# A change to a kernel

A Trainium2 kernel in Tile for eight cores. Each change is traced through the code before it is run; then its result is given, and at the end why.

## The inputs

From the reference program:

~~~python
D_MODEL = 1024
BATCH = 1
SEQ = 256
DEPTH = 1
DEC_BATCH = 1
DEC_SEQ = 4096
PAST_LEN = 512
GRID_W = 64
CHUNK = 128
ROWS_PER_CHUNK = CHUNK // GRID_W
D_MIX = D_MODEL
D_A = D_MIX // 2
D_B = D_MIX - D_A
HEAD_A = 64
H_A = D_A // HEAD_A
H_B = 8
HEAD_B = D_B // H_B
LORA_W = 64
LORA_A = 64
D_IN = 3 * D_A + D_A + 2 * LORA_W + 2 * LORA_A + 3 * D_B
NORM_EPS = 1e-6
GN_EPS = 6.4e-4
DECAY_OFFSET = 0.5
L2_EPS = 1e-12
kernel_name = 'bidir_rwkv7_chunk_gmlp_hybrid_step'
_drawn_inputs = setup_float32
def setup_float32(seed: int = 0) -> dict:
    key = jax.random.key(0)
    ks = jax.random.split(key, 32)
    f32 = jnp.float32
    nrm = lambda k, shape, s: s * jax.random.normal(k, shape, f32)
    st_shape = (DEC_BATCH, DEPTH, H_A, HEAD_A, HEAD_A)
    return {
        'x_prompt': nrm(ks[0], (BATCH, SEQ, D_MODEL), 1.0),
        'x_sample': nrm(ks[1], (DEC_BATCH, DEC_SEQ, D_MODEL), 1.0),
        'c': nrm(ks[2], (DEC_BATCH, D_MODEL), 1.0),
        'state_fwd': nrm(ks[3], st_shape, 1.0),
        'state_bwd': nrm(ks[4], st_shape, 1.0),
        'c_ctx': nrm(ks[5], (D_MODEL,), 1.0),
        'ln_pre': 1.0 + nrm(ks[6], (DEPTH, D_MODEL), 0.05),
        'ln_post': 1.0 + nrm(ks[7], (DEPTH, D_MODEL), 0.05),
        'w_mod': nrm(ks[8], (DEPTH, D_MODEL, 3 * D_MODEL), 0.5 * D_MODEL ** -0.5),
        'b_mod': nrm(ks[9], (DEPTH, 3 * D_MODEL), 0.02),
        'w_in': nrm(ks[10], (DEPTH, D_MODEL, D_IN), D_MODEL ** -0.5),
        'ts_mu': 0.25 + nrm(ks[11], (DEPTH, 2, 3 * D_A), 0.1),
        'w0': nrm(ks[12], (DEPTH, 2, D_A), 0.5),
        'w_up': nrm(ks[13], (DEPTH, 2, LORA_W, D_A), 0.5 * LORA_W ** -0.5),
        'a0': nrm(ks[14], (DEPTH, 2, D_A), 0.2),
        'a_up': nrm(ks[15], (DEPTH, 2, LORA_A, D_A), 0.5 * LORA_A ** -0.5),
        'k_k': 0.85 + nrm(ks[16], (DEPTH, 2, D_A), 0.05),
        'k_a': 1.0 + nrm(ks[17], (DEPTH, 2, D_A), 0.05),
        'r_k': nrm(ks[18], (DEPTH, 2, H_A, HEAD_A), 0.1),
        'gn_w': 1.0 + nrm(ks[19], (DEPTH, D_A), 0.05),
        'gn_b': nrm(ks[20], (DEPTH, D_A), 0.02),
        'sgu_ln_g': 1.0 + nrm(ks[21], (DEPTH, D_B), 0.05),
        'sgu_ln_b': nrm(ks[22], (DEPTH, D_B), 0.02),
        'w_s': nrm(ks[23], (DEPTH, H_B, CHUNK, CHUNK), CHUNK ** -0.5),
        'b_s': 1.0 + nrm(ks[24], (DEPTH, H_B, CHUNK), 0.1),
        'w_out': nrm(ks[25], (DEPTH, D_MIX, D_MODEL), D_MIX ** -0.5),
    }
def setup_float32(seed=0):
    import zlib
    import numpy as np
    out = dict(_drawn_inputs(seed))
    spreads = {}
    factors = {'state_fwd': 8.0,
     'state_bwd': 8.0,
     'ln_post': 3.847,
     'gn_w': 7.265,
     'gn_b': 40.31,
     'sgu_ln_g': 6.514,
     'sgu_ln_b': 36.21,
     'b_s': 3.208,
     'r_k': 3.412}
    for name, (base, spread) in spreads.items():
        noise = np.random.default_rng([zlib.crc32(name.encode()), seed]).standard_normal(out[name].shape)
        drawn = base * np.exp(spread * noise) if base else spread * noise
        out[name] = __import__('jax').numpy.asarray(drawn.astype(out[name].dtype))
    for name, factor in factors.items():
        out[name] = (out[name] * factor).astype(out[name].dtype)
    return out
def setup_inputs():
    return {k: jnp.asarray(v).astype(jnp.bfloat16) for k, v in setup_float32(0).items()}
~~~

## The kernel

This version passes the check below. Parts that the changes do not touch are left out, as marked.

~~~python
import math
import numpy as np
import ml_dtypes
import concourse.bass as bass
import concourse.tile as tile
from concourse import mybir
from concourse.kernels.custom_comms.mesh import tile_mesh_allgather_device
BF = mybir.dt.bfloat16
F32 = mybir.dt.float32
ACT = mybir.ActivationFunctionType
ALU = mybir.AluOpType
EG = [list(range(8))]
L = 546
PO = 514
NC = 9
CK = 64
CDEC = math.exp(-0.5)
def input_shard_spec():
    m = ("core_a", "core_b", "hbm")
    return {"w_mod": (None, None, m), "b_mod": (None, m)}
def _consts():
    P = np.arange(128)
    t = P % 64
    cols = {}
    arrs = []
    off = 0
    def add(name, a):
        nonlocal off
        a = np.asarray(a, np.float32).reshape(128, -1)
        cols[name] = (off, a.shape[1])
        arrs.append(a)
        off += a.shape[1]
    add("ident", np.eye(128))
    c = np.arange(64)
    add("i64", (t[:, None] == c[None, :]))
    lt = (c[None, :] < t[:, None]).astype(np.float32)
    gt = (c[None, :] > t[:, None]).astype(np.float32)
    ge = (c[None, :] >= t[:, None]).astype(np.float32)
    le = (c[None, :] <= t[:, None]).astype(np.float32)
    top = (P < 64)[:, None]
    def vari(a, b):
        return [a, b, np.where(top, a, b)]
    def dbl(a):
        return np.concatenate([a, a], 1)
    add("mN", np.concatenate([dbl(x) for x in vari(-lt, -gt)], 1))
    add("mNT", np.concatenate([dbl(x) for x in vari(-gt, -lt)], 1))
    add("mQ", np.concatenate([dbl(x) for x in vari(ge, le)], 1))
    add("mK", np.concatenate([dbl(x) for x in (-lt, -lt, -gt, -gt, -lt, -gt)], 1))
    blk64 = (P[:, None] // 64 == P[None, :] // 64)
    add("tri", np.concatenate([blk64 & (P[:, None] <= P[None, :]), blk64 & (P[:, None] >= P[None, :])], 1))
    cnt = np.zeros((128, 2, 544))
    tt = np.arange(544)
    cnt[0, 0] = tt % 64 + 1
    cnt[0, 1] = np.where(tt < 512, 64 - tt % 64, 32 - tt % 32)
    add("cnt", cnt)
    add("ones", np.ones((128, 128)))
    blk = (P[:, None] // 64 == P[None, :] // 64).astype(np.float32)
    add("blk", blk)
    add("cen", np.eye(128) - blk / 64)
    sk = np.zeros((128, 8, 16))
    for d in range(2):
        for j in range(4):
            for e in range(2):
                sk[64 * e:64 * e + 64, d * 4 + j, d * 8 + 2 * j + e] = 1
    add("selk", sk)
    sg = np.zeros((128, 4, 8))
    for m in range(4):
        for f in range(2):
            sg[64 * f:64 * f + 64, m, 2 * m + f] = 1 / 64
    add("selg", sg)
    skT = np.zeros((128, 1024))
    for r in range(16):
        skT[r, 64 * r:64 * r + 64] = 1
    add("selkT", skT)
    sgT = np.zeros((128, 512))
    for r in range(8):
        sgT[r, 64 * r:64 * r + 64] = 1
    add("selgT", sgT)
    return np.concatenate(arrs, 1).astype(ml_dtypes.bfloat16), cols
def _flags():
    f = np.ones((8, 4), np.float32)
    f[0, 0] = 0
    f[7, 1] = 0
    f[0, 2] = 0
    f[7, 3] = 0
    return f.astype(ml_dtypes.bfloat16)
def kernel(tc, ins, outs):
    nc = tc.nc
    PE, V, S, G = nc.tensor, nc.vector, nc.scalar, nc.gpsimd
    load = {"a": 0.0, "v": 0.0}
    def ncols(ap):
        n = 1
        for s in ap.shape[1:]:
            n *= s
        return n
    def evac(out, in_, eng=None):
        n = ncols(in_)
        ca, cv = 190 + 0.83 * n, 70 + 1.04 * n
        if eng is None:
            eng = "a" if load["a"] + ca <= load["v"] + cv else "v"
        if eng == "a":
            load["a"] += ca
            return S.copy(out, in_)
        load["v"] += cv
        return V.tensor_copy(out, in_)
    def act(out, in_, func, **kw):
        load["a"] += 200 + 0.83 * ncols(in_)
        return S.activation(out, in_, func, **kw)
    def tt(out, a, b, op=ALU.mult, eng=None, psum=False):
        if eng is G:
            return G.tensor_tensor(out, a, b, op=op)
        load["v"] += 70 + (1.04 if psum else 0.55) * ncols(out)
        return V.tensor_tensor(out, a, b, op=op)
    def mm(out, lhsT, rhs, start=True, stop=True):
        return PE.matmul(out, lhsT, rhs, start=start, stop=stop, skip_group_check=True)
    NOS = mybir.DependencyInfo(mybir.DependencyClass.NoSync, mybir.DependencyReason.DATA)
    def sep(prev):
        w = PE.ldweights(ident[:])
        for p in prev:
            tc.add_manual_dep(w.ins, p.ins.name, NOS, reason="row tiles share a bank")
        return w
    def after(insts, w):
        for p in insts:
            tc.add_manual_dep(p.ins, w.ins.name, NOS, reason="row tiles share a bank")
    xs, xp = ins["x_sample"], ins["x_prompt"]
    w_in, w_out = ins["w_in"], ins["w_out"]
    out_p, out_s, out_f, out_b = outs
    pid = nc.partition_id()
    carr, ccol = _consts()
    ctab = nc.inline_tensor(carr, name="ctab")
    ftab = nc.inline_tensor(_flags(), name="ftab")
    from contextlib import ExitStack
    top = ExitStack()
    pers = top.enter_context(tc.sbuf_pool(name="pers", bufs=1))
    ps = top.enter_context(tc.psum_pool(name="ps", bufs=1))
    def mmt(name="mm"):
        return ps.tile([128, 1024], F32, tag="mm", bufs=4, name=name)
    cst = pers.tile([128, carr.shape[1]], BF, name="cst")
    nc.sync.dma_start(cst[:], ctab[:, :])
    def C(name):
        o, n = ccol[name]
        return cst[:, o:o + n]
    class _I:
        def __getitem__(self, k):
            return C("ident")[k] if k != slice(None) else C("ident")
    ident = _I()
    idn = C("ident")
    i64 = C("i64")
    flg = pers.tile([128, 4], BF, name="flg")
    nc.sync.dma_start(flg[:], ftab[bass.ds(pid, 1), :].to_broadcast([128, 4]))
    epsn = pers.tile([128, 4], F32, name="epsn")
    V.memset(epsn[:, 0:1], 1e-6)
    V.memset(epsn[:, 1:2], 6.4e-4)
    V.memset(epsn[:, 2:3], 1e-12)
    V.memset(epsn[:, 3:4], 4e-6)
    p1 = ExitStack()
    wp = p1.enter_context(tc.sbuf_pool(name="wp", bufs=1))
    hT = wp.tile([128, 8, 548], BF, name="hT")
    eps_ = ExitStack()
    ep = eps_.enter_context(tc.sbuf_pool(name="ep", bufs=1))
    prow = ep.tile([128, 128], BF, name="prow")
    V.memset(prow[:], 0.0)
    R = {}
    nrow = 0
    def ld(name, ap, n):
        nonlocal nrow
        R[name] = nrow
        nc.scalar.dma_start(prow[nrow:nrow + n, :], ap)
        nrow += n
    ld("c", ins["c"].rearrange("o (r p) -> (o r) p", p=128), 8)
    ld("cc", ins["c_ctx"].rearrange("(r p) -> r p", p=128), 8)
    ld("bmod", ins["b_mod"].rearrange("o (r p) -> (o r) p", p=128), 3)
    ld("lnpre", ins["ln_pre"].rearrange("o (r p) -> (o r) p", p=128), 8)
    ld("lnpost", ins["ln_post"].rearrange("o (r p) -> (o r) p", p=128), 8)
    ld("a0", ins["a0"].rearrange("o d (r p) -> (o d r) p", p=128), 8)
    ld("kk", ins["k_k"].rearrange("o d (r p) -> (o d r) p", p=128), 8)
    ld("ka", ins["k_a"].rearrange("o d (r p) -> (o d r) p", p=128), 8)
    ld("rk", ins["r_k"].rearrange("o d (r e) p -> (o d r) (e p)", e=2), 8)
    ld("lng", ins["sgu_ln_g"].rearrange("o (r p) -> (o r) p", p=128), 4)
    for d in range(2):
        ld("mu%d" % d, ins["ts_mu"][:, d, 0:1024].rearrange("o (r p) -> (o r) p", p=128), 8)
    for d in range(2):
        ld("muv%d" % d, ins["ts_mu"][:, d, 1024:1536].rearrange("o (r p) -> (o r) p", p=128), 4)
    ld("gnb", ins["gn_b"].rearrange("o (r p) -> (o r) p", p=128), 4)
    pps = mmt("pps")
    ppsb = pps[:].bitcast(BF)
    PE.transpose(ppsb[:, 0:128], prow[:], idn)
    prm = pers.tile([128, 128], F32, name="prm")
    V.tensor_copy(prm[:], ppsb[:, 0:128])
    def pr(name, i, n=1):
        return prm[:, R[name] + i:R[name] + i + n]
    wm = ep.tile([128, 8, 384], BF, name="wm")
    nc.sync.dma_start(wm[:], ins["w_mod"][0].rearrange("(k p) n -> p k n", p=128))
    thc = ep.tile([128, 16], F32, name="thc")
    S.activation(thc[:], pr("c", 0, 16), ACT.Tanh, scale=0.5)
    sc = ep.tile([128, 8, 2], BF, name="sc")
    V.scalar_tensor_tensor(sc[:].rearrange("p k w -> p w k"), thc[:].rearrange("p (w k) -> p w k", w=2), 1.0,
                           pr("c", 0, 16).rearrange("p (w k) -> p w k", w=2), op0=ALU.add, op1=ALU.mult)
    mps = mmt("mps")
    for j in range(3):
        for k in range(8):
            mm(mps[:, 2 * j:2 * j + 2], wm[:, k, 128 * j:128 * j + 128], sc[:, k, :], start=(k == 0), stop=(k == 7))
    mmine = pers.tile([128, 6], F32, name="mmine")
    for j in range(3):
        V.tensor_scalar(mmine[:, 2 * j:2 * j + 2], mps[:, 2 * j:2 * j + 2], 0.5, pr("bmod", j), op0=ALU.mult, op1=ALU.add)
    mall = pers.tile([128, 8, 6], F32, name="mall")
    tile_mesh_allgather_device(tc, mall[:], mmine[:], "R p f -> S p R f", replica_groups=EG)
    mv = mall[:].rearrange("p r (j w) -> p w (r j)", j=3)
    shift = pers.tile([128, 2, 8], F32, name="shift")
    V.tensor_copy(shift[:], mv[:, :, 0:8])
    asc = pers.tile([128, 2, 8], F32, name="asc")
    V.scalar_tensor_tensor(asc[:], mv[:, :, 8:16], 1.0, pr("lnpre", 0, 8).unsqueeze(1).to_broadcast([128, 2, 8]),
                           op0=ALU.add, op1=ALU.mult)
    gp = pers.tile([128, 2, 8], F32, name="gp")
    tt(gp[:], mv[:, :, 16:24], pr("lnpost", 0, 8).unsqueeze(1).to_broadcast([128, 2, 8]))
    xt = [ep.tile([128, 1024], BF, name="xt%d" % i) for i in range(5)]
    for i in range(4):
        nc.sync.dma_start(xt[i][:], xs[0, bass.ds(pid * 512 + 128 * i, 128), :])
    V.memset(xt[4][:], 0.0)
    nc.sync.dma_start(xt[4][0:32, :], xp[0, bass.ds(pid * 32, 32), :])
    nc.sync.dma_start(xt[4][32:33, :], xp[0, bass.ds((pid * 32 + 255) % 256, 1), :])
    nc.sync.dma_start(xt[4][33:34, :], xp[0, bass.ds((pid * 32 + 32) % 256, 1), :])
    nc.sync.dma_start(xt[4][34:35, :], xs[0, bass.ds((pid * 512 + 4095) % 4096, 1), :])
    nc.sync.dma_start(xt[4][35:36, :], xs[0, bass.ds((pid * 512 + 512) % 4096, 1), :])
    ssq = ep.tile([128, 8], F32, name="ssq")
    xn = []
    for i in range(5):
        junk = ep.tile([128, 1024], BF, tag="junk", bufs=2, name="junk")
        S.activation(junk[:], xt[i][:], ACT.Square, accum_out=ssq[:, i:i + 1])
    rsx = ep.tile([128, 8], F32, name="rsx")
    S.activation(rsx[:, 0:5], ssq[:, 0:5], ACT.Sqrt, scale=1.0 / 1024, bias=epsn[:, 0:1])
    V.reciprocal(rsx[:, 0:5], rsx[:, 0:5])
    for i in range(5):
        t = ep.tile([128, 1024], BF, tag="xn%d" % i, name="xn")
        V.tensor_scalar(t[:], xt[i][:], rsx[:, i:i + 1], None, op0=ALU.mult)
        xn.append(t)
    for k in range(8):
        tp = mmt("tp")
# ... lines 239 to 251 left out
    def wload(name, c0, n):
        t = wp.tile([128, 8, 512], BF, tag="win", bufs=3, name="win")
        nc.sync.dma_start(t[:, :, 0:n], w_in[0, :, c0:c0 + n].rearrange("(k p) n -> p k n", p=128))
        wpieces[name] = t
    def proj(wfn):
        pt = mmt("pj")
        for k in range(8):
            mm(pt[:, 0:512], wfn(k), hT[:, k, 0:512], start=(k == 0), stop=(k == 7))
            mm(pt[:, 512:548], wfn(k), hT[:, k, 512:548], start=(k == 0), stop=(k == 7))
        return pt
    def c1(name, j):
        return lambda k: wpieces[name][:, k, 128 * j:128 * j + 128]
    mu = [[None] * 12 for _ in range(3)]
    muc = wp.tile([128, 3, 12], F32, name="muc")
# ... lines 266 to 270 left out
    def mkdg(base):
        dg = wp.tile([128, 12, 128], BF, tag="dg", bufs=2, name="dg")
        for i in range(12):
            a, b = i % 3, base + i // 3
            G.tensor_scalar(dg[:, i, :], idn, muc[:, a, b:b + 1], 0.0, op0=ALU.mult, op1=ALU.add)
        return dg
    act_p = ExitStack()
    rkvp = act_p.enter_context(tc.sbuf_pool(name="rkvp", bufs=1))
    rT = rkvp.tile([128, 4, L], BF, name="rT")
    kT = rkvp.tile([128, 4, L], BF, name="kT")
    vT = pers.tile([128, 4, L], BF, name="vT")
    def shifted(dst, dg, j, wfn):
        pt = proj(wfn)
        pre = wp.tile([128, 548], BF, tag="pre", bufs=2, name="pre")
        evac(pre[:], pt[:, 0:548])
        st = mmt("st")
        for a, o in ((2, 1), (0, 0), (1, 2)):
            mm(st[:, 0:512], dg[:, 3 * j + a, :], pre[:, o:o + 512], start=(a == 2), stop=(a == 1))
            mm(st[:, 512:546], dg[:, 3 * j + a, :], pre[:, o + 512:o + 546], start=(a == 2), stop=(a == 1))
        evac(dst[:, j, :], st[:, 0:L])
# ... lines 291 to 297 left out
    wup = wp.tile([128, 2, 512], BF, name="wup")
    aup = wp.tile([128, 2, 512], BF, name="aup")
    w0r = wp.tile([128, 2, 512], BF, name="w0r")
# ... lines 301 to 307 left out
    twd = wp.tile([128, L], BF, name="twd")
    act(twd[:], pt[:, 1:547], ACT.Tanh)
    pt = proj(c1("lo", 1))
    adT = wp.tile([128, L], BF, name="adT")
    evac(adT[:], pt[:, 1:547])
    tok = [(128 * i, 128) for i in range(4)] + [(PO, 32)]
    dgr = mkdg(0)
    for j in range(4):
# ... lines 316 to 323 left out
    dps = ExitStack()
    dp = dps.enter_context(tc.sbuf_pool(name="dp", bufs=1))
    sqk = dp.tile([128, 4, L], BF, tag="tha", name="sqk")
    tt(sqk[:], kT[:], kT[:])
    kkp = wp.tile([128, 8], F32, name="kkp")
    V.tensor_tensor(kkp[:], pr("kk", 0, 8), pr("kk", 0, 8), op=ALU.mult)
    k2s = wp.tile([128, 8, 16], BF, name="k2s")
    tt(k2s[:], C("selk").rearrange("p (a b) -> p a b", a=8), kkp[:].unsqueeze(2).to_broadcast([128, 8, 16]))
    kkrow = wp.tile([16, 1024], BF, name="kkrow")
    nc.scalar.dma_start(kkrow[:], ins["k_k"].rearrange("o d n -> o (d n)").to_broadcast([16, 1024]))
    sTk = wp.tile([16, 1024], BF, name="sTk")
# ... lines 335 to 339 left out
    rs16 = wp.tile([16, L], F32, name="rs16")
    act(rs16[:], pt[0:16, 0:L], ACT.Sqrt, bias=epsn[0:16, 2:3])
    V.reciprocal(rs16[:], rs16[:])
    rs16b = wp.tile([16, L], BF, name="rs16b")
    V.tensor_copy(rs16b[:], rs16[:])
    KR = pers.tile([128, 2, 4, 2, 576], BF, name="KR")
    BK = pers.tile([128, 2, 4, 2, 576], BF, name="BK")
    for t in (KR, BK):
        G.memset(t[:, :, :, :, 544:576], 0.0)
    GC = pers.tile([128, 2, 4, NC], F32, name="GC")
    rkd = rkvp.tile([128, 2, 4, L], BF, name="rkd")
    kac = wp.tile([128, 2, 8], F32, name="kac")
    V.tensor_scalar(kac[:, 0, :], pr("ka", 0, 8), 0.5, None, op0=ALU.mult)
    V.tensor_scalar(kac[:, 1, :], pr("ka", 0, 8), -0.5, 1.0, op0=ALU.mult, op1=ALU.add)
    a0h = wp.tile([128, 8], F32, name="a0h")
    V.tensor_scalar(a0h[:], pr("a0", 0, 8), 0.5, None, op0=ALU.mult)
    def s16(ap):
        return ap.rearrange("p j (c t) -> p j c t", t=64)
    for d in range(2):
        tha = dp.tile([128, 4, L], BF, tag="tha", name="tha")
        fk = dp.tile([128, 4, L], BF, tag="fk", name="fk")
        kk = dp.tile([128, 4, L], BF, tag="kk", name="kk")
        E = dp.tile([128, 4, NC, 65], BF, tag="E", name="E")
        ei = dp.tile([128, 4, 544], BF, tag="ei", name="ei")
        th = dp.tile([128, 5, 512], BF, tag="th", name="th")
        for i, (t0, n) in enumerate(tok):
            pt = mmt("lw")
            mm(pt[0:n, 0:512], twd[:, t0:t0 + n], wup[:, d, :], start=True, stop=False)
            mm(pt[0:n, 0:512], C("ones")[:, 0:n], w0r[:, d, :], start=False, stop=True)
            act(th[0:n, i, :], pt[0:n, 0:512], ACT.Tanh, scale=0.5)
# ... lines 370 to 413 left out
    mixT = pers.tile([128, 8, L], BF, name="mixT")
    rkb = wp.tile([128, 8, 128], BF, name="rkb")
    tt(rkb[:], C("blk").unsqueeze(1).to_broadcast([128, 8, 128]), pr("rk", 0, 8).unsqueeze(2).to_broadcast([128, 8, 128]))
    sza = pers.tile([128, 4, L], BF, name="sza")
    bon = pers.tile([128, 4, L], BF, name="bon")
    def silu2(dst, pt):
        t = wp.tile([128, L], BF, tag="tz", bufs=2, name="tz")
        act(t[:], pt[:, 1:547], ACT.Tanh, scale=0.5)
        load["v"] += 70 + 1.04 * L
        V.scalar_tensor_tensor(dst, t[:], 1.0, pt[:, 1:547], op0=ALU.add, op1=ALU.mult)
# ... lines 424 to 433 left out
    wst = wp.tile([128, 8, 128], BF, name="wst")
    wsTs = wp.tile([128, 8, 128], BF, name="wsTs")
# ... lines 436 to 441 left out
    wsp = wp.tile([32, 8, 128], BF, name="wsp")
    nc.scalar.dma_start(wsp[:], ins["w_s"][0, :, bass.ds((pid * 32) % 128, 32), :].rearrange("g p q -> p g q"))
    wsTp = wp.tile([128, 8, 32], BF, name="wsTp")
    pt = mmt("wt2")
# ... lines 446 to 449 left out
    bsr = wp.tile([128, 8, 128], BF, name="bsr")
    bsp = wp.tile([128, 8, 32], BF, name="bsp")
    G.memset(bsr[:], 0.0)
    G.memset(bsp[:], 0.0)
    nc.scalar.dma_start(bsr[0:1], ins["b_s"][:, :, :])
    nc.scalar.dma_start(bsp[0:1], ins["b_s"][:, :, bass.ds((pid * 32) % 128, 32)])
    lnb = wp.tile([128, 512], BF, name="lnb")
    nc.scalar.dma_start(lnb[:], ins["sgu_ln_b"][:, :].to_broadcast([128, 512]))
    Cs = wp.tile([128, 4, 128], BF, name="Cs")
    Cp = wp.tile([128, 4, 32], BF, name="Cp")
# ... lines 460 to 470 left out
    vn = wp.tile([128, 5, 512], BF, name="vn")
    mvs = wp.tile([128, 5, 2], F32, name="mvs")
    for i, (t0, n) in enumerate([(1 + 128 * i, 128) for i in range(4)] + [(515, 32)]):
        pt = mmt("vb")
        for k in range(8):
            mm(pt[0:n, 0:512], hT[:, k, t0:t0 + n], wpieces["vb"][:, k, :], start=(k == 0), stop=(k == 7))
        st6 = wp.tile([128, 6], F32, tag="st6", bufs=2, name="st6")
        V.bn_stats(st6[0:n], pt[0:n, 0:512])
        V.bn_aggr(mvs[0:n, i, :], st6[0:n])
        rs = wp.tile([128, 1], F32, tag="rs1", bufs=2, name="rs")
# ... lines 481 to 484 left out
    vmine = nc.dram_tensor("vmine", [32, 512], BF)
    vall = nc.dram_tensor("vall", [8, 32, 512], BF)
    nc.sync.dma_start(vmine[:, :], vn[0:32, 4, :])
    tile_mesh_allgather_device(tc, vall[:, :, :], vmine[:, :], replica_groups=EG)
    vnp = wp.tile([128, 512], BF, name="vnp")
    nc.sync.dma_start(vnp[:], vall[:, :, :].rearrange("r t c -> (r t) c")[bass.ds((pid // 4) * 128, 128), :])
    for ct in range(4):
        uz = wp.tile([128, L], BF, tag="uz", bufs=2, name="uz")
# ... lines 493 to 501 left out
        sg = wp.tile([128, 544], BF, tag="sg", bufs=2, name="sg")
# ... lines 503 to 510 left out
    lps = ExitStack()
    late = lps.enter_context(tc.sbuf_pool(name="late", bufs=1))
    yac = late.tile([128, 4, 544], F32, name="yac")
    RP = late.tile([128, 2, 4, 544], BF, name="RP")
    GSm = late.tile([128, 2, 2, 4, 128], BF, name="GSm")
    gps = ExitStack()
    gp_ = gps.enter_context(tc.sbuf_pool(name="gp_", bufs=1))
    mN, mNT, mQ = (C(n).rearrange("p (v n) -> p v n", v=3) for n in ("mN", "mNT", "mQ"))
    mK = C("mK").rearrange("p (v s n) -> p v s n", v=3, s=2)
    def gt(shape, tag, bufs=2):
        return gp_.tile(shape, BF, tag=tag, bufs=bufs, name=tag)
# ... lines 522 to 530 left out
    for i in range(5):
# ... lines 532 to 537 left out
        else:
            G.memset(t[:], 0.0)
            for s in range(2):
                for j in range(4):
                    mm(pt[64 * s:64 * s + 32, 128 * j:128 * j + 128], vT[:, j, PO:PO + 32], idn)
                evac(t[64 * s:64 * s + 32].rearrange("p j e n -> p (j e n)"), pt[64 * s:64 * s + 32, 0:512])
        vA.append(t)
    H2 = [slice(0, 64), slice(64, 128)]
    seen = set()
    state = [SP0[:, 0], SP0[:, 1]]
    def hgroup(tile_i, dd, P0):
        prompt = tile_i == 4
        ds = [0, 1] if prompt else [dd, dd]
        cols = [512, 512] if prompt else [128 * tile_i, 128 * tile_i + 64]
        va = vA[tile_i]
        mv_ = 2 if prompt else dd
        cs_ = [slice(c, c + 64) for c in cols]
        UN = [(f, e, jj) for e in range(2) for f in range(2) for jj in range(2)]
# ... lines 556 to 559 left out
        for j in range(4):
            f, jj = j % 2, j // 2
            for s in range(2):
                for e in range(2):
                    r, cc, d = H2[e], cs_[s], ds[s]
                    mm(vx[H2[s], e, :, f, jj, :], BK[r, d, j, 0, cc], KR[r, d, j, :, cc])
                    mm(vy[H2[s], e, 0, f, jj, :], KR[r, d, j, 0, cc], BK[r, d, j, 0, cc])
                    mm(vy[H2[s], e, 1, f, jj, :], BK[r, d, j, 1, cc], KR[r, d, j, 1, cc])
        nA = gt([128, 2, 2, 4, 64], "nA")
        qk = gt([128, 2, 2, 2, 4, 64], "qk")
        def fe(ap):
            return ap.rearrange("p e f jj n -> p f e (jj n)")
        def du(ap):
            return ap.rearrange("p f (e jj) n -> p f e (jj n)", e=2)
        def mb(m):
            return m.unsqueeze(1).unsqueeze(1).to_broadcast([128, 2, 2, 128])
# ... lines 576 to 580 left out
        def level(src, kX, kT, kXT, lev):
# ... lines 582 to 587 left out
            for p in range(2):
                if lev < 5:
                    views.append(q[p][:, 0:768].rearrange("p (k u n) -> p k u n", k=3, u=4))
                else:
                    views.append(q5[:, 512 * p:512 * p + 256].rearrange("p (u n) -> p u n", u=4).unsqueeze(1))
            first = {}
            def go(p, h, bank, out, lhsT, rhs):
                k_ = (p, h, bank)
                mm(out, lhsT, rhs, start=k_ not in first, stop=True)
                first[k_] = 1
            for h in range(2):
                for u in range(4):
                    for p in range(2):
                        P = H2[p]
                        v = views[p]
                        o = H2[h]
                        X, XT = src[P, h, kX, u, :] if kX is not None else None, src[P, h, kXT, u, :]
# ... lines 605 to 633 left out
        for j in range(4):
            f, jj = j % 2, j // 2
            for s in range(2):
                for e in range(2):
                    r, cc, d = H2[e], cs_[s], ds[s]
                    mm(va_[H2[f], e, s, jj, :], KR[r, d, j, 0, cc], BK[r, d, j, 1, cc])
        nAk = gt([128, 2, 4, 64], "nAk")
        tt(nAk[:].rearrange("p s (e jj) n -> p e s (jj n)", e=2), va_.rearrange("p e s jj n -> p e s (jj n)"),
# ... lines 642 to 657 left out
        for j in range(4):
            f, jj = j % 2, j // 2
            for s in range(2):
                mm(vc[H2[f], s, jj, :], KR[:, ds[s], j, 0, cs_[s]], idn)
        kA = gt([128, 2, 2, 128], "kA")
        evac(kA[:].rearrange("p s jj n -> p (s jj n)"), qc[:, 0:512])
# ... lines 664 to 697 left out
        else:
            rh = KR[:, dd, :, 1, cols[0]:cols[0] + 128].rearrange("p (jj f) n -> p f jj n", f=2)
            tt(Rb[:].rearrange("p f jj s n -> p f jj (s n)"), rh, vk[:, :, 0].rearrange("p f jj s n -> p f jj (s n)"), op=ALU.subtract, psum=True)
        for hh in range(2):
            r = H2[hh]
            tt(P0[r, :, :, :, r].rearrange("p f jj s n -> p f (jj s) n"),
               idn[r, r].unsqueeze(1).unsqueeze(1).to_broadcast([64, 2, 4, 64]),
               vk[r, :, 1].rearrange("p f jj s n -> p f (jj s) n"), op=ALU.subtract, psum=True)
        zA = gt([128, 2, 2, 4, 64], "zA")
        tt(zA[:].rearrange("p f k u n -> p f (k u n)"), qk[:, :, 1].rearrange("p f k u n -> p f (k u n)"),
           q2[:].rearrange("p (f n) -> p f n", f=2), op=ALU.add, psum=True)
        yield
        q = mmt("h")
        vh = q[:].rearrange("p (s x) -> p s x", s=2)[:, :, 0:256].rearrange("p s (j n) -> p s j n", j=4)
        for e in range(2):
            for j in range(4):
                f, jj = j % 2, j // 2
                for s in range(2):
                    mm(vh[H2[e], s, j, :], zA[H2[s], f, 1, 2 * e + jj, :], va[H2[s], j, e, :])
        H = gt([128, 2, 4, 64], "H")
        evac(H[:].rearrange("p s j n -> p s (j n)"), q[:].rearrange("p (s x) -> p s x", s=2)[:, :, 0:256])
        py = mmt("y")
        vyy = py[:].rearrange("p (s a j n) -> p s a j n", s=2, a=2, j=4)
        m1 = []
        for e in range(2):
            for j in range(4):
                f, jj = j % 2, j // 2
                for s in range(2):
                    m1.append(mm(vyy[H2[e], s, 0, j, :], va[H2[s], j, e, :], zA[H2[s], f, 0, 2 * e + jj, :], start=(j == 0), stop=False))
        yield
        pc = mmt("ch")
        SPg = gt([128, 2, 4, 128], "SPg%d" % dd)
        start_st = {}
        order = [0, 1] if prompt or dd == 0 else [1, 0]
        for k, s in enumerate(order):
            d = ds[s]
            pv = pc[:, 512 * k:512 * k + 512].rearrange("p (j n) -> p j n", j=4)
            cur_st = SP0[:, d] if prompt else state[d]
            m1.append(mm(pv[:, :, 0:64], idn, H[:, s], start=True, stop=False))
            for j in range(4):
                f, jj = j % 2, j // 2
                m1.append(mm(pv[:, j, :], P0[:, f, jj, s, :], cur_st[:, j, :], start=False, stop=True))
            start_st[s] = cur_st
            ch = 8 if prompt else 2 * tile_i + s
            last = (not prompt) and k == 1 and tile_i == (3 if dd == 0 else 0)
            dst = GSm[:, 1, d] if prompt else GSm[:, 0, d] if last else SPg[:, k]
            tt(dst, pv, GC[:, d, :, ch].unsqueeze(2).to_broadcast([128, 4, 128]), psum=True)
            if not prompt:
                state[d] = dst
            if k == 0:
                yield
        prev = m1
        for e in range(2):
            w = sep(prev)
            r = H2[e]
            curm = []
            for s in range(2):
                for j in range(4):
                    f, jj = j % 2, j // 2
                    for a in range(2):
                        curm.append(mm(vyy[r, s, a, j, :], start_st[s][r, j, 64 * a:64 * a + 64], Rb[r, f, jj, s, :], start=False, stop=True))
            after(curm, w)
            prev = curm
        if prompt:
            evac(yac[:, :, 512:544], vyy[:, 0, 0, :, 0:32])
            tt(yac[:, :, 512:544], yac[:, :, 512:544], vyy[:, 1, 0, :, 0:32], op=ALU.add, psum=True)
            for s in range(2):
                evac(RP[:, s, :, 512:544], vyy[:, s, 1, :, 0:32])
        else:
            ya = yac[:, :, cols[0]:cols[0] + 128].rearrange("p j (s n) -> p s j n", s=2)
            if tile_i in seen:
                tt(ya, ya, vyy[:, :, 0], op=ALU.add, psum=True)
            else:
                seen.add(tile_i)
                evac(ya, vyy[:, :, 0])
            evac(RP[:, dd, :, cols[0]:cols[0] + 128].rearrange("p j (s n) -> p s j n", s=2), vyy[:, :, 1])
        yield
    for gs in ([hgroup(4, 0, P0s[2])],) + tuple([hgroup(i, 0, P0s[0]), hgroup(3 - i, 1, P0s[1])] for i in range(4)):
        live = list(gs)
        while live:
            for g_ in list(live):
                try:
                    next(g_)
                except StopIteration:
                    live.remove(g_)
    GSx = late.tile([128, 2, 2, 4, 128], BF, name="GSx")
    gfl = GSm[:].rearrange("p a d j n -> p (a d j) n")
    gxl = GSx[:].rearrange("p a d j n -> p (a d j) n")
    V.tensor_copy(gxl[:, :, 0:64], gfl[:, :, 0:64])
    pt = mmt("pst")
    pb = pt[:].bitcast(BF)[:, 0:1024].rearrange("p (u n) -> p u n", n=64)
    prev = []
    for hh in range(2):
        r = slice(64 * hh, 64 * hh + 64)
        w = sep(prev) if hh else None
        cur = [PE.transpose(pb[r, u, :], gfl[r, u, 64:128], idn[r, r]) for u in range(16)]
        if w is not None:
            after(cur, w)
        prev = cur
    evac(gxl[:, :, 64:128], pb)
    gps.close()
    xps = ExitStack()
    xpp = xps.enter_context(tc.sbuf_pool(name="xpp", bufs=1))
    wo = xpp.tile([128, 8, 1024], BF, name="wo")
    nc.scalar.dma_start(wo[:], w_out[0].rearrange("(k p) n -> p k n", p=128))
    GSa = xpp.tile([128, 8, 2048], BF, name="GSa")
    tile_mesh_allgather_device(tc, GSa[:], GSx[:].rearrange("p a d j n -> p (a d j n)"), "R p f -> S p R f", replica_groups=EG)
    ga = GSa[:].rearrange("p r (a d j n) -> p r a d j n", a=2, d=2, j=4)
    hist = xpp.tile([128, 9, 2, 2, 4, 64], BF, name="hist")
    G.memset(hist[:, 0, 1], 0.0)
    s0 = xpp.tile([64, 2, 8, 64], BF, name="s0")
    for d, nm in ((0, "state_fwd"), (1, "state_bwd")):
        nc.scalar.dma_start(s0[:, d], ins[nm][0, 0].rearrange("h v k -> v h k"))
    pt = mmt("s0")
    pb = pt[:].bitcast(BF)[:, 0:512].rearrange("p (d j n) -> p d j n", d=2, j=4)
    for d in range(2):
        for j in range(4):
            PE.transpose(pb[:, d, j, :], s0[:, d, 2 * j:2 * j + 2, :].rearrange("v h k -> v (h k)"), idn[0:64, 0:64])
    V.tensor_copy(hist[:, 0, 0], pb)
    for i in range(8):
        pt = mmt("pf")
        pv = pt[:].rearrange("p (a d j n) -> p a d j n", a=2, d=2, j=4)
        prev = []
        for ph in range(2):
            w = sep(prev) if ph else None
            cur = []
            for a in range(2):
                e = (a + ph) % 2
                r = slice(64 * e, 64 * e + 64)
                for d in range(2):
                    rr = i if d == 0 else 7 - i
                    for j in range(4):
                        cur.append(mm(pv[r, a, d, j, :], ga[r, rr, a, d, j, 64:128], hist[r, i, a, d, j, :], start=True, stop=True))
            if w is not None:
                after(cur, w)
            prev = cur
        for d in range(2):
            rr = i if d == 0 else 7 - i
            tt(hist[:, i + 1, :, d], pv[:, :, d], ga[:, rr, :, d, :, 0:64], op=ALU.add, psum=True)
    pt = mmt("fs")
    pb = pt[:].bitcast(BF)[:, 0:1024].rearrange("p (d j n) -> p d j n", d=2, j=4)
    for d in range(2):
        for j in range(4):
            PE.transpose(pb[0:64, d, j, :], hist[:, 8, 1, d, j, :], idn)
    fin = xpp.tile([64, 2, 8, 64], BF, name="fin")
    V.tensor_copy(fin[:].rearrange("p d (j e) n -> p d j (e n)", e=2), pb[0:64])
    nc.scalar.dma_start(out_f[0, 0].rearrange("h v k -> v h k"), fin[:, 0])
    nc.scalar.dma_start(out_b[0, 0].rearrange("h v k -> v h k"), fin[:, 1])
    sbd = xpp.tile([128, 2, 2, 4, 128], BF, name="sbd")
    G.memset(sbd[:], 0.0)
    vpid = nc.vector.partition_id()
    for hh in range(2):
        r = slice(64 * hh, 64 * hh + 64)
        V.tensor_copy(sbd[r, 0, :, :, r], hist[r, bass.ds(vpid, 1), :, 0].rearrange("p o a j n -> p (o a) j n"))
        V.tensor_copy(sbd[r, 1, :, :, r], hist[r, bass.ds(7 - vpid, 1), :, 1].rearrange("p o a j n -> p (o a) j n"))
    y = xpp.tile([128, 4, L], BF, name="y")
    G.memset(y[:, :, 512:514], 0.0)
    for m in range(4):
        pt = mmt("yc")
        for d in range(2):
            mm(pt[:, 0:512], sbd[:, d, 0, m, :], RP[:, d, m, 0:512], start=(d == 0), stop=(d == 1))
            mm(pt[:, 512:544], sbd[:, d, 1, m, :], RP[:, d, m, 512:544], start=(d == 0), stop=(d == 1))
        tt(y[:, m, 0:512], yac[:, m, 0:512], pt[:, 0:512], op=ALU.add, psum=True)
        tt(y[:, m, PO:PO + 32], yac[:, m, 512:544], pt[:, 512:544], op=ALU.add, psum=True)
    yc = xpp.tile([128, 4, L], BF, name="yc")
    sq = xpp.tile([128, 4, L], BF, name="sq")
    vtf = mmt("vt")
    for m in range(4):
        pt = mmt("cn")
        mm(pt[:, 0:512], C("cen"), y[:, m, 0:512])
        mm(pt[:, 512:L], C("cen"), y[:, m, 512:L])
        evac(yc[:, m, :], pt[:, 0:L])
        tt(sq[:, m, :], yc[:, m, :], yc[:, m, :])
        sg_ = C("selg").rearrange("p (m n) -> p m n", m=4)[:, m, :]
        mm(vtf[0:8, 0:512], sg_, sq[:, m, 0:512], start=(m == 0), stop=(m == 3))
        mm(vtf[0:8, 512:L], sg_, sq[:, m, 512:L], start=(m == 0), stop=(m == 3))
    r8 = xpp.tile([8, L], F32, name="r8")
    S.activation(r8[:], vtf[0:8, 0:L], ACT.Sqrt, bias=epsn[0:8, 1:2])
    V.reciprocal(r8[:], r8[:])
    r8b = xpp.tile([8, L], BF, name="r8b")
    V.tensor_copy(r8b[:], r8[:])
    gnr = xpp.tile([8, 512], BF, name="gnr")
    nc.scalar.dma_start(gnr[:], ins["gn_w"][:, :].to_broadcast([8, 512]))
    sTg = xpp.tile([8, 512], BF, name="sTg")
    tt(sTg[:], C("selgT")[0:8, :], gnr[:])
    for m in range(4):
        pt = mmt("rb")
        mm(pt[:, 0:512], sTg[:, 128 * m:128 * m + 128], r8b[:, 0:512])
        mm(pt[:, 512:L], sTg[:, 128 * m:128 * m + 128], r8b[:, 512:L])
        tt(yc[:, m, :], yc[:, m, :], pt[:, 0:L], psum=True)
        tt(yc[:, m, :], yc[:, m, :], sza[:, m, :])
        tt(mixT[:, m, :], yc[:, m, :], bon[:, m, :], op=ALU.add)
    gbc = xpp.tile([128, 2, 1024], BF, name="gbc")
    for w_ in range(2):
        pt = mmt("gb")
        for k in range(8):
            dgt = xpp.tile([128, 128], BF, tag="dgt", bufs=2, name="dgt")
            V.tensor_scalar(dgt[:], idn, gp[:, w_, k:k + 1], None, op0=ALU.mult)
            mm(pt[:, 128 * k:128 * k + 128], C("ones"), dgt[:])
        evac(gbc[:, w_], pt[:])
    omine = nc.dram_tensor("omine", [544, 1024], BF)
    oall = nc.dram_tensor("oall", [8, 544, 1024], BF)
    for i, (t0, n) in enumerate(tok):
        w_ = 0 if i < 4 else 1
        pt = mmt("op")
        for kt in range(8):
            for hh in range(2):
                mm(pt[0:n, 512 * hh:512 * hh + 512], mixT[:, kt, t0:t0 + n], wo[:, kt, 512 * hh:512 * hh + 512], start=(kt == 0), stop=(kt == 7))
        junk = xpp.tile([128, 1024], BF, tag="junk", bufs=2, name="junk")
        rr = xpp.tile([128, 1], F32, tag="rr", bufs=2, name="rr")
        S.activation(junk[0:n], pt[0:n, :], ACT.Square, accum_out=rr[0:n])
        S.activation(rr[0:n], rr[0:n], ACT.Sqrt, scale=1.0 / 1024, bias=epsn[0:n, 3:4])
        V.reciprocal(rr[0:n], rr[0:n])
        ot = xpp.tile([128, 1024], BF, tag="ot", bufs=2, name="ot")
        V.scalar_tensor_tensor(ot[0:n], pt[0:n, :], rr[0:n], gbc[0:n, w_], op0=ALU.mult, op1=ALU.mult)
        xr = xpp.tile([128, 1024], BF, tag="xr", bufs=2, name="xr")
        nc.sync.dma_start(xr[0:n, :], xs[0, bass.ds(pid * 512 + t0, n), :] if i < 4 else xp[0, bass.ds(pid * 32, 32), :])
        tt(ot[0:n], ot[0:n], xr[0:n, :], op=ALU.add)
        nc.sync.dma_start(omine[128 * i:128 * i + n, :], ot[0:n])
    tile_mesh_allgather_device(tc, oall[:, :, :], omine[:, :], replica_groups=EG)
    for r in range(8):
        nc.sync.dma_start(out_s[0, 512 * r:512 * r + 512, :], oall[r, 0:512, :])
        nc.scalar.dma_start(out_p[0, 32 * r:32 * r + 32, :], oall[r, 512:544, :])
    xps.close()
    lps.close()
    top.close()
~~~

## The check

Each version is built for the chip and then run in the instruction-level simulator with its race detector on. The run must end, and the outputs must be finite and agree with the reference within bounds. A version can fail by a data race, a semaphore race, a deadlock, NaN or inf, wrong values, a read of memory that it has not written, or a refusal by the build. The simulator fills memory that was never written with NaN and refuses most reads of bytes that still belong to an earlier tile. Tile gives a tile its slot at its first write; tiles of one tag take their slots in the order in which the code first writes them, while other ready work may be reordered; a deadlock over slots is found when the kernel is built.

## Change 1, to the kernel above

~~~diff
--- before.py
+++ after.py
@@ -5,6 +5,7 @@
 import concourse.tile as tile
 from concourse import mybir
 from concourse.kernels.custom_comms.mesh import tile_mesh_allgather_device
+from concourse.libnrt import PhysicalAddress, get_dma_mask_from_physical, logical_to_physical_core_id
 BF = mybir.dt.bfloat16
 F32 = mybir.dt.float32
 ACT = mybir.ActivationFunctionType
@@ -895,29 +896,46 @@
             V.tensor_scalar(dgt[:], idn, gp[:, w_, k:k + 1], None, op0=ALU.mult)
             mm(pt[:, 128 * k:128 * k + 128], C("ones"), dgt[:])
         evac(gbc[:, w_], pt[:])
-    omine = nc.dram_tensor("omine", [544, 1024], BF)
-    oall = nc.dram_tensor("oall", [8, 544, 1024], BF)
+    land = [nc.dram_tensor("land%d" % i, [8, n, 1024], BF) for i, (t0, n) in enumerate(tok)]
+    ots = []
     for i, (t0, n) in enumerate(tok):
         w_ = 0 if i < 4 else 1
         pt = mmt("op")
         for kt in range(8):
             for hh in range(2):
                 mm(pt[0:n, 512 * hh:512 * hh + 512], mixT[:, kt, t0:t0 + n], wo[:, kt, 512 * hh:512 * hh + 512], start=(kt == 0), stop=(kt == 7))
-        junk = xpp.tile([128, 1024], BF, tag="junk", bufs=2, name="junk")
+        xr = xpp.tile([128, 1024], BF, tag="xr", bufs=2, name="xr")
+        nc.sync.dma_start(xr[0:n, :], xs[0, bass.ds(pid * 512 + t0, n), :] if i < 4 else xp[0, bass.ds(pid * 32, 32), :])
+        junk = xpp.tile([128, 1024], BF, tag="junk", bufs=1, name="junk")
         rr = xpp.tile([128, 1], F32, tag="rr", bufs=2, name="rr")
         S.activation(junk[0:n], pt[0:n, :], ACT.Square, accum_out=rr[0:n])
         S.activation(rr[0:n], rr[0:n], ACT.Sqrt, scale=1.0 / 1024, bias=epsn[0:n, 3:4])
         V.reciprocal(rr[0:n], rr[0:n])
-        ot = xpp.tile([128, 1024], BF, tag="ot", bufs=2, name="ot")
+        ot = xpp.tile([128, 1024], BF, tag="ot%d" % i, name="ot")
         V.scalar_tensor_tensor(ot[0:n], pt[0:n, :], rr[0:n], gbc[0:n, w_], op0=ALU.mult, op1=ALU.mult)
-        xr = xpp.tile([128, 1024], BF, tag="xr", bufs=2, name="xr")
-        nc.sync.dma_start(xr[0:n, :], xs[0, bass.ds(pid * 512 + t0, n), :] if i < 4 else xp[0, bass.ds(pid * 32, 32), :])
         tt(ot[0:n], ot[0:n], xr[0:n, :], op=ALU.add)
-        nc.sync.dma_start(omine[128 * i:128 * i + n, :], ot[0:n])
-    tile_mesh_allgather_device(tc, oall[:, :, :], omine[:, :], replica_groups=EG)
-    for r in range(8):
-        nc.sync.dma_start(out_s[0, 512 * r:512 * r + 512, :], oall[r, 0:512, :])
-        nc.scalar.dma_start(out_p[0, 32 * r:32 * r + 32, :], oall[r, 512:544, :])
+        ots.append(ot)
+    with tc.collective(replica_groups=EG, shared_outs=[l[:, :, :] for l in land], sems=5) as cc:
+        for arm in tc.SwitchCoreId([mybir.EngineType.Pool]):
+            rank = arm.logical % 8
+            base = arm.logical - rank
+            phys = [logical_to_physical_core_id(base + r, arm.node_id_4) for r in range(8)]
+            masks = [get_dma_mask_from_physical(p, phys[0]) for p in phys]
+            pa = PhysicalAddress.from_phys(phys[0], node_id=arm.node_id_4)
+            for i, (t0, n) in enumerate(tok):
+                cc.remote_dma(land[i][rank, :, :], ots[i][0:n, :], remote_sem=cc.sems[i], pid=pa.pnc, routing_id=pa.rid,
+                              dma_engine_mask=masks[rank])
+            if rank == 0:
+                for i in range(5):
+                    cc.wait_inc(cc.sems[i], sum(m.bit_count() for m in masks), acquire=[land[i][:, :, :]])
+    with tc.If(pid == 0):
+        for i, (t0, n) in enumerate(tok):
+            if i < 4:
+                for h in range(2):
+                    (nc.sync, nc.scalar)[h].dma_start(
+                        out_s[0].rearrange("(r t) c -> r t c", r=8)[4 * h:4 * h + 4, t0:t0 + n, :], land[i][4 * h:4 * h + 4, :, :])
+            else:
+                nc.scalar.dma_start(out_p[0].rearrange("(r t) c -> r t c", r=8), land[i][:, :, :])
     xps.close()
     lps.close()
     top.close()
~~~

### Trace

1. Hunks, in the diff's order.
 - Import: adds `PhysicalAddress`, `get_dma_mask_from_physical` and `logical_to_physical_core_id`.
 - DRAM: `omine` and `oall` go. `land[0..3]` [8,128,1024] and `land[4]` [8,32,1024] come, with a list `ots`.
 - Loop: the `xr` load moves ahead of `junk`, `junk` goes from 2 slots to 1, `ot` gets five tags `ot0..ot4`, and the store to `omine` goes.
 - Exchange: the all-gather goes. A `tc.collective` with five semaphores sends each `ots[i]` to core 0.
 - Output: the sixteen copies made by every core go. Nine copies under `tc.If(pid == 0)` come.

2. Indices first. `tok` is (0,128), (128,128), (256,128), (384,128), (514,32).
 - For i=0 the source `ots[0][0:128,:]` is 128×1024, and the destination `land[0][rank,:,:]` is 128×1024. For i=2 the shapes are the same.
 - For i=4 the source `ots[4][0:32,:]` and `land[4][rank]` are both 32×1024.
 - On the output side, `out_s[0].rearrange("(r t) c -> r t c", r=8)` has t=512. For i=2, h=1 it takes rows r=4..7, t=256..383, from `land[2][4:8]`, so rank r lands at 512r+256. The old path put token 512r+t there.
 - For i=4, `t0`=514 would overrun t=512, but the branch `if i < 4` keeps it out. `out_p` gets r, t=32 whole, so the prompt rows match too.

3. Who writes `land` before the read? Core 0's reads cover all eight ranks of each tensor. Every arm issues five `cc.remote_dma(land[i][rank, :, :], ...)`, rank 0 included, so ranks 0 to 7 cover all rows. There are 8×128 or 8×32 rows, with no overlap between ranks.

4. The loop by hand, with its slots.
 - Trip 0: `pt` op takes a slot of `mm`, 4 KiB, two banks. `xr` slot 0 is written by the DMA, then `junk` by ScalarE, `rr`, `ot0`, and the add reads `xr`.
 - Trip 1: `junk` needs its only slot back. The first trip's Square is its only accessor and lies on the same ScalarE queue, and no later instruction reads `junk`. No cycle arises.
 - Trip 2: `xr` returns to slot 0, released by the add of trip 0. That add waits only on the load and on `ot0`.
 - Trip 4: `ot4` has its own tag. The first writes of `xr` now precede those of `junk` and `ot`, but each is a separate tag. Slot order within each tag stays the code's order.
 - `ot4` is written only in rows 0:32 and only rows 0:32 are sent. No unwritten byte is read.

5. Does SBUF still hold it? `junk` saves 2048 bytes and `ot` adds 3×2048, so growth is 4096 per partition. The sum at this point is near the limit, so it is formed in bytes, rounded to 32.
 - `pers`: `cst` has 5536 columns = 11072. Small tiles 992, `vT` 4384, `KR`+`BK` 36864, `GC` 288, `mixT` 8736, `sza`+`bon` 8768. Total 71104.
 - `late`: `yac` 8704, `RP` 8704, `GSm` 4096, `GSx` 4096. Total 25600.
 - `xpp`, first part: `wo` 16384, `GSa` 32768, `hist` 18432, `s0`+`fin` 4096, `sbd` 4096, `y`+`yc`+`sq` 13152.
 - `xpp`, second part: `r8` 2208, `r8b` 1120, `gnr`+`sTg` 2048, `gbc` 4096, `dgt` 512, `rr` 64, `junk` 2048, `ot` 10240, `xr` 4096. Total 115360.
 - Sum 212064. The Trainium skill's SBUF page gives about 208 KiB usable. That leaves about 800 bytes.

6. Step 5 rests on tiles that are printed. `SP0`, `P0s` and the start of `vA` are in left-out lines (partly left out: level). They follow `gp_`'s opening, and their last printed uses precede `gps.close()`, but their pool is not visible. A 2 KiB tile of theirs in `pers` would overflow. The `wp` pool's close is not printed either; had it stayed open, the passing version could not have fit beside `xpp`, since `hT` and three `win` slots alone take over 32 KiB. With two `junk` slots the sum would be 214112, past the limit, so the cut to one slot agrees with a total that just fits. The space question stays a modest risk.

7. Semaphore counts. Sender `rank` uses `dma_engine_mask=masks[rank]`, and `masks[rank]` is built from (phys[rank], phys[0]). Core 0 waits for `sum(m.bit_count() for m in masks)` on `cc.sems[i]`.
 - With one increment per engine in the mask, sender 0 gives popcount(masks[0]), sender 3 popcount(masks[3]), sender 7 popcount(masks[7]). The sum is exactly the wait's value.
 - Can the wait pass on a partial arrival? The full sum needs every sender's every engine, so no subset meets it. Five sends share no arrival semaphore, since i selects a separate one, and so a later tile's early completions cannot fill an earlier count. The Trainium skill's DMA page warns of exactly that sharing.
 - How `remote_dma` counts engines inside a mask is not stated by the Trainium skill.

8. Is the send ordered after its source? `ots[i]` is finished by VectorE's `tt(ot...)`, and the send is a traced access of `ots[i][0:n, :]` inside the Tile context, issued from Pool. The source is SBUF and the destination DRAM, both reachable by DMA. No later instruction writes any `ot` slot, since `xps.close()`, `lps.close()` and `top.close()` follow with no new tile. A late read of the source therefore meets no overwrite in this kernel.

9. Is the remote write ordered against anything at core 0? `land` has no earlier reader or writer, so an early sender overwrites nothing. Core 0's reads come after `cc.wait_inc(..., acquire=[land[i][:, :, :]])`, which names the same bytes. The reads run on sync and scalar queues while the wait is on Pool, so Tile must carry the dependency from the acquire. The acquire gives it the access to do so.

10. Could the collective hang? Core 0's arm issues its five sends before its five waits, and the arms of the other seven cores send and make no `cc.wait_inc` call. Nothing a sender needs comes from core 0's waits. No cycle is present. No DMA transpose is issued in the printed lines, so the hang between remote writes and X-bar transposes has no partner there.

11. The removed all-gather delivered every row to all cores, and all cores wrote `out_s` and `out_p`. Now cores 1 to 7 write neither, though all still write `out_f` and `out_b`. Does that leave unwritten output? Core 0's copies cover out_s rows 0..4095 (4 tiles × 2 halves × 4 ranks × 128) and out_p rows 0..255. Whether the check reads other cores' copies is not shown. If it does, those would be NaN. The deliberate gather to core 0 fits a result taken from it.

12. Values: the `ot` arithmetic is unchanged, only the load was moved, and bf16 is copied without a cast. `pid == 0` matches `rank == 0`, taking `arm.logical % 8` as the group rank, the same numbering as `EG`.

13. Weighing. No certain fault appears. Residual risks are the tight SBUF total, unwritten outputs on cores 1 to 7, and the builder's counting of masked increments. The riskiest new access is core 0's read of `land[i]`, closed by `cc.wait_inc(cc.sems[i], sum(...), acquire=[land[i][:, :, :]])`. The forecast is that the version passes.

Verdict before the run: it passes the check (chance of passing: 70 in 100).

### Result

The version passed the check.

## Why change 1 passed

A near version produced NaN or inf:

~~~text
concourse.bass_interp.WorkerFailure: Worker process crashed during simulation: 5 (exit code 1), 6 (exit code 1)
Worker 5 raised bass_rust.NonfiniteError: land0 has 524288 nan elements, 100%
(The other workers' errors are in this exception's `raised`, and on stderr.)
~~~

From that version to this one:

~~~diff
--- before.py
+++ after.py
@@ -929,11 +929,12 @@
                 for i in range(5):
                     cc.wait_inc(cc.sems[i], sum(m.bit_count() for m in masks), acquire=[land[i][:, :, :]])
-    for i, (t0, n) in enumerate(tok):
-        if i < 4:
-            for h in range(2):
-                (nc.sync, nc.scalar)[h].dma_start(
-                    out_s[0].rearrange("(r t) c -> r t c", r=8)[4 * h:4 * h + 4, t0:t0 + n, :], land[i][4 * h:4 * h + 4, :, :])
-        else:
-            nc.scalar.dma_start(out_p[0].rearrange("(r t) c -> r t c", r=8), land[i][:, :, :])
+    with tc.If(pid == 0):
+        for i, (t0, n) in enumerate(tok):
+            if i < 4:
+                for h in range(2):
+                    (nc.sync, nc.scalar)[h].dma_start(
+                        out_s[0].rearrange("(r t) c -> r t c", r=8)[4 * h:4 * h + 4, t0:t0 + n, :], land[i][4 * h:4 * h + 4, :, :])
+            else:
+                nc.scalar.dma_start(out_p[0].rearrange("(r t) c -> r t c", r=8), land[i][:, :, :])
     xps.close()
     lps.close()
~~~

The easiest place to break is the copy-out from `land`. Every core declares the five tensors, but every `cc.remote_dma(land[i][rank, :, :], ...)` is routed by `phys[0]`, so only core 0's copies receive data. On cores 1 to 7 `land` stays unwritten. `with tc.If(pid == 0):` keeps those cores from reading it.

The near version ran the same copies on every core. Worker 5 stopped with "land0 has 524288 nan elements, 100%". That is 4×128×1024, exactly one `land[i][4 * h:4 * h + 4, :, :]` source. Which half it was is not named.

On core 0, `acquire=[land[i][:, :, :]]` makes the later reads of those bytes wait for the full sum of the mask bit counts, with a separate semaphore per tensor. This rests on a settled fact: the announcement itself executes nothing, and later accesses of the acquired buffers wait. After the join such a read waits for the largest count over the arms, which is core 0's own. The five `ot%d` tags give each source a slot of its own, so all five can be held until they are sent.

The rule about NaN comes from the check's text and the message.

On a chip. No chip run of this version is shown, and a pass in the simulator leaves that open.

The trace in hindsight. The forecast was right. Step 11 decided it, but only in part: it saw that cores 1 to 7 skip the outputs, and never asked what their `land` holds, which is the fault of the near version. Step 3 stops at "Core 0's reads cover all eight ranks".

Step 9 is false in "the wait is on Pool": `block_collective` is not set, so the call executes nothing and later accesses of `land[i]` wait. Step 10's "before its five waits" gives a false ground: these announcements hold no queue.

Step 5 recounts to 212064 and about 800 bytes spare. Step 6 guessed at left-out pools; the pass settles that the space suffices. It also settles the mask count and that outputs from core 0 satisfy the check.

To carry over. When an all-gather becomes a gather into one core, check that every later read of the landing buffer runs only on that core and waits through `acquire=` for the full count, because the other cores' copies are never written.
